# A change to a kernel

A Trainium2 kernel in raw Bass. Each change is traced through the code before it is run; then its result is given, and at the end why.

## The inputs

From the reference program:

~~~python
D_MODEL = 1024
BATCH = 1
SEQ = 512
DEPTH = 1
N_META = 16
CHUNK = 128
ROPE_BASE = 10000.0
EPS = 1e-6
MLA_HEADS = 8
MLA_Q_LORA = 384
MLA_KV_LORA = 256
MLA_NOPE = 64
MLA_ROPE = 32
MLA_V = 64
MLA_QK = MLA_NOPE + MLA_ROPE
RET_HEADS = 8
RET_DK = 64
RET_DV = 128
PEER_HEADS = 8
PEER_NKEYS = 128
PEER_EXPERTS = PEER_NKEYS * PEER_NKEYS
PEER_DQ = 128
PEER_TOPK = 16
PEER_BLOCK = 256
IN_SIZES = (MLA_Q_LORA, MLA_KV_LORA, MLA_ROPE, RET_HEADS * RET_DK, RET_HEADS * RET_DK,
            RET_HEADS * RET_DV, RET_HEADS * RET_DV, D_MODEL, D_MODEL)
IN_WIDTH = sum(IN_SIZES)
GLA_HEADS = 4
GLA_DK = 64
GLA_DV = 128
GLA_GATE_RANK = 16
GLA_GATE_TAU = 16.0
GLA_CHUNK = 64
GLA_QK = GLA_HEADS * GLA_DK
GLA_V = GLA_HEADS * GLA_DV
ATTN_HEADS = 8
ATTN_HEAD_DIM = 64
ATTN_DIM = ATTN_HEADS * ATTN_HEAD_DIM
DILATED_PAIRS = ((128, 1), (512, 4), (2048, 16))
ATTN_BLOCK = 128
MIX_WIDTH = GLA_V + ATTN_DIM
IN_WIDTH_2 = sum(IN_SPLITS)
D_FF = 2816
CONV_WIDTH = 3
N_MOD = 6
def setup_inputs(seed=0):
    out = dict(first_inputs(seed))
    for name, value in second_inputs(seed + 1).items():
        if name != "x":
            out[name + "_2"] = value
    return out
def setup_inputs(seed=0):
    import zlib
    import numpy as np
    out = dict(_drawn_inputs(seed))
    spreads = {}
    factors = {'g_q_lora': 7.537,
     'g_kv_lora': 6.575,
     'g_qk_q': 7.953,
     'g_qk_k': 7.256,
     'g_ret_gn': 3.468,
     'norm1_g_2': 8.0,
     'gla_b_gate_2': 8.0,
     'gla_norm_g_2': 8.0,
     'q_norm_g_2': 8.0,
     'k_norm_g_2': 8.0,
     'norm2_g_2': 8.0,
     'conv_b_2': 8.0}
    for name, (base, spread) in spreads.items():
        noise = np.random.default_rng([zlib.crc32(name.encode()), seed]).standard_normal(out[name].shape)
        drawn = base * np.exp(spread * noise) if base else spread * noise
        out[name] = __import__('jax').numpy.asarray(drawn.astype(out[name].dtype))
    for name, factor in factors.items():
        out[name] = (out[name] * factor).astype(out[name].dtype)
    return out
~~~

## The kernel

This version passes the check below. Parts that the changes do not touch are left out, as marked.

~~~python
from contextlib import ExitStack
import numpy as np
import concourse.bass as bass
from concourse import mybir
from concourse.alu_op_type import AluOpType as ALU
ACT = mybir.ActivationFunctionType
AX = mybir.AxisListType
F32 = mybir.dt.float32
F32R = mybir.dt.float32r
U32 = mybir.dt.uint32
P = 128
D = 1024
KD = D // P
SEQ = 512
NT = SEQ // P
META = 16
KEYS = SEQ + META
EPS = 1e-6
NEG = -1e30
BANK = 512
MLA_H, MLA_QL, MLA_KVL, NOPE, ROPE, MLA_V = 8, 384, 256, 64, 32, 64
QK = NOPE + ROPE
# ... lines 23 to 25 left out
HALF = SEQ // 2
GLA_H, GLA_DK, GLA_DV, GLA_CHUNK, GLA_RANK, GLA_TAU = 4, 64, 128, 64, 16, 16.0
DIL_H, DIL_E = 8, 64
DFF = 2816
NF = DFF // P
def shape_constants():
# ... lines 32 to 51 left out
    col = np.arange(KEYS)[None, :]
    delta = META + 3 * P + p - col
    out["c_causal"] = np.where(delta >= 0, 0.0, NEG).astype(np.float32)[:, None, :].copy()
    delta = 3 * P + p - np.arange(SEQ)[None, :]
    mult = (delta <= 128).astype(int) + (delta % 4 == 0) + (delta % 16 == 0)
    scale = DIL_E ** -0.5
    bias = []
    for h in range(DIL_H):
        slope = 2.0 ** (-8.0 * (h + 1) / DIL_H)
        b = (-slope * delta + np.log(np.maximum(mult, 1))) / scale
# ... lines 62 to 73 left out
        self.engine, self.sem, self.n = engine, sem, 0
# ... lines 75 to 78 left out
class Phase:
# ... lines 80 to 94 left out
    def ps(self, name, shape, dt=F32):
        return self.stack.enter_context(self.nc.psum_tensor(f"{self.name}_{name}", list(shape), dt))
# ... lines 97 to 107 left out
    def __init__(self, raw, loads):
        self.raw, self.loads = raw, loads(raw)
class Tables:
    def __init__(self, ph, **tables):
        self.tiles = {name: ph.sb(name, shape) for name, (shape, _) in tables.items()}
        self.loads = [(self.tiles[name][:], src) for name, (_, src) in tables.items()]
    def __getitem__(self, name):
        return self.tiles[name]
def load_early(sp, sem, early):
    loads = [x for e in early for x in e.loads]
    for dst, src in loads:
        sp.dma_start(dst, src).then_inc(sem, 16)
    if loads:
# ... lines 121 to 126 stand in the diff
        fac = ph.sb("fac", [P, KD])
        ssq = ph.sb("ssq", [P, 5])
        ms = ph.sb("ms", [P, 5])
        rstd = ph.sb("rstd", [P, 5])
        half = ph.sb("half", [P, 5])
# ... lines 132 to 138 stand in the diff
        act_out, dve_out, hi_made, lo_made, ready, dve_link, pool_link = (
# ... lines 140 to 145 stand in the diff
            sp.dma_start(gain[:], gain_dram).then_inc(gained, 16)
            if load is not None:
                x_dram, meta_dram = load
                for t in range(NT):
                    sp.dma_start(resid[:, t, :], x_dram[t * P:(t + 1) * P, :]).then_inc(loaded[t], 16)
                sp.dma_start(meta[0:META, :], meta_dram).then_inc(loaded[NT], 16)
            load_early(sp, early_landed, early)
        @block.scalar
        def _(act):
            for i, (t, rows, col) in enumerate(tiles):
                if load is not None:
                    act.wait_ge(loaded[t], 16)
                act.activation(junk[0:rows, :], src(t, rows), ACT.Square, accum_out=ssq[0:rows, t:t + 1]).then_inc(sums, 1)
                act.wait_ge(sums, i + 1)
            act.wait_ge(ready, 1)
            for i, (t, rows, col) in enumerate(tiles):
# ... lines 162 to 169 stand in the diff
                act.wait_ge(dve_out, i + 1)
                act.activation(hs[:, 0, :, col:col + rows], whole[:, i % 2, :, 0:rows], ACT.Copy).then_inc(hi_made, 1)
        @block.gpsimd
        def _(pool):
            link = Link(pool, pool_link)
            link(pool.memset(half[:], -0.5))
            def split(i):
                t, rows, col = tiles[i]
                pool.wait_ge(hi_made, i + 1)
                pool.tensor_tensor(hs[:, 1, :, col:col + rows], whole[:, i % 2, :, 0:rows],
                                   hs[:, 0, :, col:col + rows].bitcast(F32), ALU.subtract).then_inc(lo_made, 1)
            for i, (t, rows, col) in enumerate(tiles):
                if i >= 3:
                    split(i - 3)
                pool.wait_ge(means, i + 1)
                pool.tensor_tensor(rstd[0:rows, t:t + 1], ms[0:rows, t:t + 1], half[0:rows, t:t + 1], ALU.pow).then_inc(roots, 1)
# ... lines 186 to 188 left out
        def _(dve):
            link = Link(dve, dve_link)
            dve.wait_ge(gained, 16)
            if mod is None:
                link(dve.memset(shift[:], 0.0))
                dve.tensor_copy(fac[:], gain[:]).then_inc(ready, 1)
            else:
                sc, sh = mod
                link(dve.tensor_copy(shift[:], sh))
                dve.scalar_tensor_tensor(fac[:], sc, 1.0, gain[:], ALU.add, ALU.mult).then_inc(ready, 1)
            dve.wait_ge(ready, 1)
            n = len(tiles)
            for i in range(n + 1):
                if i < n:
                    t, rows, col = tiles[i]
                    dve.wait_ge(sums, i + 1)
                    dve.tensor_scalar(ms[0:rows, t:t + 1], ssq[0:rows, t:t + 1], 1.0 / D, EPS, ALU.mult, ALU.add).then_inc(means, 1)
                    dve.wait_ge(roots, i + 1)
                    if i >= 2:
                        dve.wait_ge(turned, 2 * (i - 1))
                    dve.tensor_scalar(xn[0:rows, i % 2, :], src(t, rows), rstd[0:rows, t:t + 1], None, ALU.mult).then_inc(scaled, 1)
                if i >= 1:
                    t, rows, col = tiles[i - 1]
# ... lines 212 to 220 stand in the diff
            for i, (t, rows, col) in enumerate(tiles):
# ... lines 222 to 235 stand in the diff
def project(nc, name, hs, jobs, ring, early=()):
    RAW, CUT, AHEAD = KD, 4, 3
    with Phase(nc, name) as ph:
        raw = ring.raw
        cut = ph.sb("cut", [P, CUT, 2, BANK], F32R)
        acc = ph.ps("acc", [P, 8, BANK])
        landed = [ph.sem(f"landed{i}") for i in range(RAW)]
        early_landed, hi_made, lo_made, used, done, tok_out, feat_out = (
            ph.sem(n) for n in ("early_landed", "hi_made", "lo_made", "used", "done", "tok_out", "feat_out"))
        units = [(i, k) for i in range(len(jobs)) for k in range(KD)]
        outs = [(o[1] if o[0] == "tok" else o[2]) for _, o in jobs]
        first_out = np.cumsum([0] + [len(o) for o in outs]).tolist()
        left, n_tok, n_feat = [], 0, 0
        for i, (_, o) in enumerate(jobs):
# ... lines 250 to 261 left out
        def _(sp):
            for u, (i, k) in enumerate(units):
                if u < RAW:
                    continue
# ... lines 266 to 270 left out
        def _(pe):
            for u, (i, k) in enumerate(units):
# ... lines 273 to 276 left out
                for j, dst in enumerate(outs[i]):
# ... lines 278 to 281 left out
                    if out[0] == "tok":
                        rows, col, _ = dst
                        bank = acc[0:rows, o % 8, 0:n]
                        pe.matmul(bank, hs[:, 0, k, col:col + rows], hi[:, 0:n], start=first, stop=False)
                        pe.matmul(bank, hs[:, 0, k, col:col + rows], lo[:, 0:n], start=False, stop=False)
                        ins = pe.matmul(bank, hs[:, 1, k, col:col + rows], hi[:, 0:n], start=False, stop=last)
                    else:
                        c = slice(j * P, min((j + 1) * P, n))
                        bank = acc[0:c.stop - c.start, o % 8, :]
                        pe.matmul(bank, hi[:, c], hs[:, 0, k, 0:SEQ], start=first, stop=False)
                        pe.matmul(bank, hi[:, c], hs[:, 1, k, 0:SEQ], start=False, stop=False)
                        ins = pe.matmul(bank, lo[:, c], hs[:, 0, k, 0:SEQ], start=False, stop=last)
# ... lines 294 to 298 left out
        def _(dve):
            def copy_out(i):
                wd, out = jobs[i]
                if out[0] == "tok":
                    for j, (rows, col, dst) in enumerate(outs[i]):
                        o = first_out[i] + j
                        dve.wait_ge(done, o + 1)
                        dve.tensor_copy(dst, acc[0:rows, o % 8, 0:wd.shape[1]]).then_inc(tok_out, 1)
            for u, (i, k) in enumerate(units):
# ... lines 308 to 315 left out
        def _(act):
            def copy_out(i):
                out = jobs[i][1]
                if out[0] == "feat":
                    for j, dst in enumerate(outs[i]):
                        o = first_out[i] + j
                        act.wait_ge(done, o + 1)
                        act.activation(dst, acc[0:dst.shape[0], o % 8, :], out[1]).then_inc(feat_out, 1)
            for u, (i, k) in enumerate(units):
# ... lines 325 to 331 left out
                act.activation(cut[:, u % CUT, 0, 0:n], raw[:, u % RAW, 0:n], ACT.Copy).then_inc(hi_made, 1)
# ... lines 333 to 335 left out
def out_project(nc, name, actT, w_dram, kchunks, resid, ring, gate=None, out_dram=None):
    R = 2
    steps = kchunks // R
    with Phase(nc, name) as ph:
# ... lines 340 to 343 left out
        acc = ph.ps("acc", [P, 8, BANK])
# ... lines 345 to 362 left out
        def _(act):
            def split(r, i, first=False):
# ... lines 365 to 367 left out
                act.activation(acut[:, r, 0:1, :], actT[:, bass.ds(i * R + r, 1), :], ACT.Copy)
                act.activation(wcut[:, r, 0, :], raw[:, r, :], ACT.Copy).then_inc(hi_made, 1)
# ... lines 370 to 402 left out
        def _(dve):
# ... lines 404 to 408 left out
            for i in range(2 * NT):
                t, h = divmod(i, 2)
                dst = resid[:, t, h * BANK:(h + 1) * BANK]
                dve.wait_ge(done, i + 1)
                if gate is None:
                    dve.tensor_tensor(dst, acc[:, i, :], dst, ALU.add).then_inc(added, 1)
                else:
                    dve.tensor_tensor(tmp[:, i % 2, :], acc[:, i, :], gate[:, h * BANK:(h + 1) * BANK], ALU.mult).then_inc(gated, 1)
                    dve.wait_ge(gated, i + 1)
                    dve.tensor_tensor(dst, tmp[:, i % 2, :], dst, ALU.add).then_inc(added, 1)
def attention(nc, name, consts, qT, kT, v, vmeta, table, meta, scale, oT, early):
    ident = consts["ident"]
# ... lines 421 to 423 left out
    with Phase(nc, name) as ph:
# ... lines 425 to 431 left out
        S = ph.ps("S", [P, 2, 2 * BANK])
        T = ph.ps("T", [P, 2, BANK])
        M = ph.ps("M", [P, BANK])
        O = ph.ps("O", [P, BANK])
        early_landed, scores, biased, exped, inverted, normed, turned, turned_m, copied, copied_m, pv, out = (
            ph.sem(n) for n in ("early_landed", "scores", "biased", "exped", "inverted", "normed", "turned",
# ... lines 438 to 444 left out
        def _(pe):
# ... lines 446 to 456 left out
            def turn(u):
# ... lines 458 to 461 left out
                for j in range(n + 1):
                    ins = pe.transpose(T[:, u % 2, j * P:(j + 1) * P], prob[:, u % 3, meta + j * P:meta + (j + 1) * P], ident[:])
                ins.then_inc(turned, 1)
                if meta:
                    if n == 0 and h >= 1:
                        pe.wait_ge(copied_m, h)
                    pe.transpose(M[0:meta, n * P:(n + 1) * P], prob[:, u % 3, 0:meta], ident[:]).then_inc(turned_m, 1)
# ... lines 469 to 491 left out
        def _(dve):
            def bias(u):
# ... lines 494 to 499 left out
                dve.tensor_tensor_reduce(s[:, u % 3, 0:L], S[:, u % 2, 0:L], table[:, h % nh, off:off + L], -scale, 3e38,
                                         ALU.add, ALU.min, negmax[:, u:u + 1]).then_inc(biased, 1)
# ... lines 502 to 521 left out
        def _(act):
            def expo(u):
# ... lines 524 to 526 left out
                if u >= 3:
                    act.wait_ge(turned, u - 2)
                    if meta:
                        act.wait_ge(turned_m, u - 2)
                act.activation(prob[:, u % 3, 0:L], s[:, u % 3, 0:L], ACT.Exp, bias=negmax[:, u:u + 1], scale=-1.0,
                               accum_out=rsum[:, u:u + 1]).then_inc(exped, 1)
            def copy(u):
                h, n = units[u]
                act.wait_ge(turned, u + 1)
                if n == 0 and h >= 2:
                    act.wait_ge(pv, h - 1)
                act.activation(probT[:, h % 2, 0:n + 1, n * P:(n + 1) * P],
                               T[:, u % 2, 0:(n + 1) * P].rearrange("p (j q) -> p j q", q=P), ACT.Copy).then_inc(copied, 1)
                if meta and n == NT - 1:
                    act.wait_ge(turned_m, u + 1)
                    act.activation(probTm[0:meta, h % 2, :], M[0:meta, :], ACT.Copy).then_inc(copied_m, 1)
# ... lines 543 to 548 left out
def retention(nc, consts, rq, rk, rv, rgT, gain, rope, decay_dram, decay_meta_dram, early):
    ident = consts["ident"]
    H = RET_H
    with Phase(nc, "ret") as ph:
# ... lines 553 to 565 left out
        rstd = ph.sb("rstd", [P, H, NT])
        half = ph.sb("half", [P, NT])
        yn = a[:].rearrange("p s (n e) -> p s n e", n=NT)
        S = ph.ps("S", [P, 4, BANK])
        Y = ph.ps("Y", [P, 2, BANK])
        T = ph.ps("T", [P, 2, BANK])
        names = ("early_landed", "tables", "cosed", "swapped", "roped", "turned", "copied", "scored", "decayed", "pv",
                 "meaned", "rooted", "normed", "yturned", "gated", "dve_link", "pool_link")
        (early_landed, tables, cosed, swapped, roped, turned, copied, scored, decayed, pv, meaned, rooted, normed,
# ... lines 575 to 584 left out
        def _(pool):
            link = Link(pool, pool_link)
            link(pool.memset(half[:], -0.5))
            for i, (src, t, rows, dst, col) in enumerate(jobs):
                x, o = heads(src[0:rows, t, :]), heads(b[0:rows, i % 2, :])
# ... lines 590 to 595 left out
            for h in range(H):
                pool.wait_ge(meaned, h + 1)
                pool.tensor_tensor(rstd[:, h, :], var[:, h, :], half[:], ALU.pow).then_inc(rooted, 1)
        @block.vector
        def _(dve):
            link = Link(dve, dve_link)
            for i, (src, t, rows, dst, col) in enumerate(jobs):
                if i >= 2:
                    dve.wait_ge(turned, i - 1)
                x, o = heads(src[0:rows, t, :]), heads(a[0:rows, i % 2, :])
# ... lines 606 to 608 left out
                dve.tensor_tensor(a[0:rows, i % 2, :], a[0:rows, i % 2, :], b[0:rows, i % 2, :], ALU.add).then_inc(roped, 1)
# ... lines 610 to 619 left out
            def norm(h):
# ... lines 621 to 627 left out
                dve.tensor_scalar(var[:, h, :], mv[:, h, :, 1], EPS, None, ALU.add).then_inc(meaned, 1)
# ... lines 629 to 631 left out
                for n in range(NT):
                    ins = dve.tensor_scalar(yn[:, h % 2, n, :], Y[:, h % 2, n * P:(n + 1) * P], mv[:, h, n, 0:1], rstd[:, h, n:n + 1], ALU.subtract, ALU.mult)
                ins.then_inc(normed, 1)
            def gate(h):
                dve.wait_ge(yturned, h + 1)
                dve.scalar_tensor_tensor(rgT[:, h, :], T[:, h % 2, :], gain[:, h:h + 1], rgT[:, h, :], ALU.mult, ALU.mult).then_inc(gated, 1)
# ... lines 638 to 646 left out
        def _(act):
            for i, (src, t, rows, dst, col) in enumerate(jobs):
                act.wait_ge(turned, i + 1)
                act.activation(dst[:, :, col:col + rows], T[:, i % 2, :].rearrange("p (c q) -> p c q", q=P)[:, :, 0:rows], ACT.Copy).then_inc(copied, 1)
        @block.tensor
        def _(pe):
            for i, (src, t, rows, dst, col) in enumerate(jobs):
# ... lines 654 to 656 left out
                for c in range(4):
                    ins = pe.transpose(T[:, i % 2, c * P:c * P + rows], a[0:rows, i % 2, c * P:(c + 1) * P], ident[0:rows, 0:rows])
                ins.then_inc(turned, 1)
# ... lines 660 to 683 left out
            def turn(h):
# ... lines 685 to 687 left out
                for n in range(NT):
                    ins = pe.transpose(T[:, h % 2, n * P:(n + 1) * P], yn[:, h % 2, n, :], ident[:])
# ... lines 690 to 697 left out
def mla_prepare(nc, consts, cq, ckv, tables, qT, kT, v, early):
    ident = consts["ident"]
    H = MLA_H
    with Phase(nc, "mla") as ph:
        wq, wkv, rope = (tables[n] for n in ("wq", "wkv", "rope_mla"))
        gl = [tables["g_ql"][:, k:k + 1] for k in range(3)] + [tables["g_kvl"][:, k:k + 1] for k in range(2)]
        gqk = (tables["g_q"], tables["g_k"])
        ssq = ph.sb("ssq", [P, 9])
        ms = ph.sb("ms", [P, 9])
        rstd = ph.sb("rstd", [P, 9])
# ... lines 708 to 711 left out
        cn = ph.sb("cn", [P, 2, MLA_QL])
# ... lines 713 to 718 left out
        A = ph.ps("A", [P, 2, 2, BANK])
        T = ph.ps("T", [P, 2, 2, BANK])
        names = ("early_landed", "squares", "junked", "means", "roots", "scaled", "turned1", "copied1", "made", "filled",
                 "squared", "means8", "roots8", "normed", "swapped", "roped", "turned2", "copied2", "pool_link", "dve_link")
        (early_landed, squares, junked, means, roots, scaled, turned1, copied1, made, filled, squared, means8, roots8,
         normed, swapped, roped, turned2, copied2, pool_link, dve_link) = (ph.sem(n) for n in names)
        lat = [(cq[:, t, :], P, 3, cqT, t * P, 0) for t in range(NT)]
        lat += [(ckv[:, t, 0:MLA_KVL], P, 2, ckvT, t * P, 3) for t in range(NT)]
        lat += [(ckv[0:META, NT, 0:MLA_KVL], META, 2, ckvT, SEQ, 3)]
        jobs = [(0, t, P) for t in range(NT)] + [(1, t, P) for t in range(NT)] + [(1, NT, META)]
        block = ph.block()
        @block.sync
        def _(sp):
            load_early(sp, early_landed, early)
        @block.scalar
        def _(act):
# ... lines 735 to 740 stand in the diff
                if j >= 4:
                    act.wait_ge(turned2, j - 3)
                if which == 0:
                    for b in range(2):
                        ins = act.activation(x[0:rows, j % 4, 4 * b:4 * b + 4, :], A[0:rows, j % 2, b, 0:4 * QK].rearrange("p (h e) -> p h e", e=QK), ACT.Copy)
                else:
                    for b in range(2):
                        kv = A[0:rows, j % 2, b, :].rearrange("p (h e) -> p h e", e=NOPE + MLA_V)
                        act.activation(x[0:rows, j % 4, 4 * b:4 * b + 4, 0:NOPE], kv[:, :, 0:NOPE], ACT.Copy)
                        act.activation(v[0:rows, t, 4 * b * 64:(4 * b + 4) * 64].rearrange("p (h e) -> p h e", e=MLA_V), kv[:, :, NOPE:], ACT.Copy)
                    ins = act.activation(x[0:rows, j % 4, :, NOPE:], bc(ckv[0:rows, t, MLA_KVL:], 1, H), ACT.Copy)
                ins.then_inc(filled, 1)
                act.wait_ge(filled, j + 1)
# ... lines 754 to 756 left out
            def back(j):
                which, t, rows = jobs[j]
                act.wait_ge(turned2, j + 1)
                col = 0 if t == NT else t * P + META * which
                dst = (qT, kT)[which][:, :, col:col + rows]
                for b in range(2):
                    ins = act.activation(dst[:, 4 * b:4 * b + 4, :], T[0:QK, j % 2, b, :].rearrange("p (h q) -> p h q", q=P)[:, :, 0:rows], ACT.Copy)
# ... lines 764 to 770 left out
        def _(pool):
            link = Link(pool, pool_link)
            link(pool.memset(half[:], -0.5))
            for i, (src, rows, nch, dst, col, g) in enumerate(lat):
                pool.wait_ge(means, i + 1)
                pool.tensor_tensor(rstd[0:rows, i:i + 1], ms[0:rows, i:i + 1], half[0:rows, 0:1], ALU.pow).then_inc(roots, 1)
            e = ROPE // 2
            for j in range(len(jobs) + 1):
                if j < len(jobs):
                    which, t, rows = jobs[j]
                    pool.wait_ge(means8, j + 1)
                    pool.tensor_tensor(rstd8[0:rows, j, :], ms8[0:rows, j, :], half[0:rows, 0:H], ALU.pow).then_inc(roots8, 1)
                if j == 0:
                    continue
                which, t, rows = jobs[j - 1]
                pool.wait_ge(normed, j)
                for lo, hi in ((0, e), (e, 0)):
                    ins = pool.tensor_tensor(rb[0:rows, :, lo:lo + e], x[0:rows, (j - 1) % 4, :, NOPE + hi:NOPE + hi + e], bc(rope[0:rows, t, 1, lo:lo + e], 1, H), ALU.mult)
                ins.then_inc(swapped, 1)
# ... lines 790 to 811 stand in the diff
                link(dve.tensor_reduce(ss8[0:rows, j, :], sq[0:rows, j % 2, :].rearrange("p (h e) -> p h e", e=QK), AX.X, ALU.add))
                dve.tensor_scalar(ms8[0:rows, j, :], ss8[0:rows, j, :], 1.0 / QK, EPS, ALU.mult, ALU.add).then_inc(means8, 1)
            def normalise(j):
                which, t, rows = jobs[j]
                xj = x[0:rows, j % 4]
                dve.wait_ge(roots8, j + 1)
                link(dve.tensor_tensor(xj, xj, bc(rstd8[0:rows, j, :], 2, QK), ALU.mult))
                dve.tensor_tensor(xj, xj, bc(gqk[which][0:rows, :], 1, H), ALU.mult).then_inc(normed, 1)
                dve.wait_ge(normed, j + 1)
                link(dve.tensor_tensor(ra[0:rows], xj[:, :, NOPE:], bc(rope[0:rows, t, 0, :], 1, H), ALU.mult))
                dve.wait_ge(swapped, j + 1)
                dve.tensor_tensor(xj[:, :, NOPE:], ra[0:rows], rb[0:rows], ALU.add).then_inc(roped, 1)
            for j in range(len(jobs) + 1):
# ... lines 825 to 829 left out
        def _(pe):
            for i, (src, rows, nch, dst, col, g) in enumerate(lat):
                pe.wait_ge(scaled, i + 1)
                if i >= 2:
                    pe.wait_ge(copied1, i - 1)
                for k in range(nch):
                    ins = pe.transpose(T[:, i % 2, 0, k * P:k * P + rows], cn[0:rows, i % 2, k * P:(k + 1) * P], ident[0:rows, 0:rows])
                ins.then_inc(turned1, 1)
            pe.wait_ge(copied1, len(lat))
            def make(j):
# ... lines 840 to 842 left out
                srcT, w, nch, n = ((cqT, wq, 3, 4 * QK), (ckvT, wkv, 2, BANK))[which]
                for b in range(2):
                    for k in range(nch):
                        ins = pe.matmul(A[0:rows, j % 2, b, 0:n], srcT[:, k, t * P:t * P + rows], w[:, k, b * n:(b + 1) * n],
                                        start=(k == 0), stop=(k == nch - 1))
                ins.then_inc(made, 1)
            def turn(j):
# ... lines 850 to 853 left out
                for h in range(H):
                    ins = pe.transpose(T[0:QK, j % 2, h // 4, (h % 4) * P:(h % 4) * P + rows], x[0:rows, j % 4, h, :], ident[0:rows, 0:rows])
# ... lines 856 to 864 left out
def merge(nc, oT, ygT, zaT, zrT, w_mla_dram, w_ret_dram, ring, early):
    KO, KY = 4, KD
    chunk_loads = merge_loads(w_mla_dram, w_ret_dram)
    with Phase(nc, "merge") as ph:
# ... lines 869 to 874 left out
        A = ph.ps("A", [P, 2, BANK])
        R = ph.ps("R", [P, 2, BANK])
# ... lines 877 to 881 left out
        def _(sp):
            for c in range(KD):
                if c < N:
                    continue
                sp.wait_ge(w_lo, c - N + 1)
                for dst, src in chunk_loads(raw, c):
                    sp.dma_start(dst, src).then_inc(landed[c % N], 16)
            load_early(sp, early_landed, early)
        @block.scalar
        def _(act):
            def split(c):
# ... lines 893 to 895 left out
                act.activation(wcut[:, c % N, 0], raw[:, c % N], ACT.Copy).then_inc(w_hi, 1)
            split(0)
            for k in range(KO + KY):
                act.activation(acut[:, 0, k, :], oT[:, k, :] if k < KO else ygT[:, k - KO, :], ACT.Copy).then_inc(a_hi, 1)
# ... lines 900 to 902 left out
        def _(pe):
            def product(bank, c, ks):
                for k in ks:
                    if c == 0:
                        pe.wait_ge(a_lo, k + 1)
                    pe.matmul(bank, wcut[:, c % N, 0, k, :], acut[:, 0, k, :], start=(k == ks[0]), stop=False)
                    pe.matmul(bank, wcut[:, c % N, 0, k, :], acut[:, 1, k, :], start=False, stop=False)
                    ins = pe.matmul(bank, wcut[:, c % N, 1, k, :], acut[:, 0, k, :], start=False, stop=(k == ks[-1]))
# ... lines 911 to 918 left out
        def _(dve):
# ... lines 920 to 927 left out
            for c in range(KD):
# ... lines 929 to 937 left out
                dve.tensor_tensor(zaT[:, c, :], t1[:, c % 2, :], t2[:, c % 2, :], ALU.add).then_inc(added, 1)
def up_loads(wq_dram):
    KU = KD // 2
    return lambda raw: [(raw[:, r, :, :], wq_dram[r // 2, :, KU * (r % 2):KU * (r % 2) + KU]) for r in range(8)]
def peer_up(nc, consts, half, xs, wq_dram, u_dram, keys_dram, iota_dram, act_buf, picksT, ring, early):
    ident = consts["ident"]
    C, KU = 4, KD // 2
# ... lines 945 to 958 left out
    with Phase(nc, f"up{half}") as ph:
        raw = ring.raw
        cut = ph.sb("cut", [P, CUT, 2, KU, P], F32R)
        acc = ph.ps("acc", [P, 2, BANK])
# ... lines 963 to 984 left out
        S = ph.ps("S", [P, 4, BANK])
        T = ph.ps("T", [P, BANK])
        landed = [ph.sem(f"landed{r}") for r in range(R)]
        names = ("early_landed", "loaded", "hi_made", "lo_pool", "lo_dve", "used", "out", "scored", "copied", "shiftd", "exped", "picked", "turned", "stored", "dve_link")
        early_landed, loaded, hi_made, lo_pool, lo_dve, used, out, scored, copied, shiftd, exped, picked, turned, stored, dve_link = (ph.sem(n) for n in names)
# ... lines 990 to 996 left out
        def _(sp):
            def load(r, i, src):
                ks = slice(KU * (r % 2), KU * (r % 2) + KU)
                sp.dma_start(raw[:, r], src[bass.ds(i * C + r // 2, 1), :, ks].rearrange("o p k e -> (o p) k e")).then_inc(landed[r], 16)
# ... lines 1001 to 1013 left out
        def _(act):
            def split(r, i, first=False):
# ... lines 1016 to 1019 left out
                act.activation(cut[:, r % CUT, 0], raw[:, r], ACT.Copy).then_inc(hi_made, 1)
            def query(c):
                act.wait_ge(used, 2 * c + 2)
                act.activation(act_buf[:, first_query + c:first_query + c + 1, :], acc[:, c % 2:c % 2 + 1, 0:HALF], ACT.Copy).then_inc(out, 1)
# ... lines 1024 to 1031 left out
            def copy_scores(t):
                act.wait_ge(scored, t + 1)
                for b in range(4):
                    side = b // 2
                    dst = s[:, t].rearrange("p (h c) k -> p h c k", h=H)[:, 4 * (b % 2):4 * (b % 2) + 4, side, :]
                    ins = act.activation(dst, S[:, b, :].rearrange("p (h k) -> p h k", h=4), ACT.Copy)
# ... lines 1038 to 1041 left out
            def store(t):
                act.wait_ge(turned, t + 1)
                ins = act.activation(picksT[:, :, t * P:(t + 1) * P], T[:, 0:3 * P].rearrange("p (j t) -> p j t", j=3), ACT.Copy)
# ... lines 1045 to 1073 left out
        def _(dve):
            link = Link(dve, dve_link)
            dve.wait_ge(loaded, 32)
            for t in range(TILES):
# ... lines 1078 to 1093 left out
                link(dve.tensor_tensor(cand, bc(best[:, :, 0, :], 3, K), bc(best[:, :, 1, :], 2, K), ALU.add))
# ... lines 1095 to 1121 left out
                if t >= 1:
                    dve.wait_ge(turned, t)
                for c in range(2):
                    dve.tensor_reduce(picks[:, 1 - c, :], hot[:, c], AX.X, ALU.add)
                dve.wait_ge(exped, t + 1)
                link(dve.tensor_reduce(den, ex, AX.X, ALU.add))
# ... lines 1128 to 1134 left out
        def _(pe):
            def unit(r, i, pool, first=False):
# ... lines 1137 to 1139 left out
                bank = acc[:, (r // 2) % 2, 0:HALF]
                for k in range(KU):
                    kx = KU * (r % 2) + k
                    pe.matmul(bank, cut[:, r % CUT, 0, k, :], xs[:, 0, kx, :], start=(kx == 0), stop=False)
                    pe.matmul(bank, cut[:, r % CUT, 0, k, :], xs[:, 1, kx, :], start=False, stop=False)
                    ins = pe.matmul(bank, cut[:, r % CUT, 1, k, :], xs[:, 0, kx, :], start=False, stop=(kx == KD - 1))
# ... lines 1146 to 1157 left out
            def turn(t):
# ... lines 1159 to 1161 left out
                for i in range(3):
                    ins = pe.transpose(T[:, i * P:(i + 1) * P], picks[:, i, :], ident[:])
                ins.then_inc(turned, 1)
# ... lines 1165 to 1179 left out
def peer_gate(nc, half, iota, picksT, act_buf, early):
# ... lines 1181 to 1185 left out
    with Phase(nc, f"gate{half}") as ph:
# ... lines 1187 to 1191 left out
        acc = ph.ps("acc", [P, R, BANK])
# ... lines 1193 to 1220 left out
        def _(act):
            def squares(r, n, first=False):
                if not first:
                    act.wait_ge(done, n - R + 1)
                for g in range(G // 2):
                    t = n * G + G // 2 + g
                    ins = act.activation(square[:, r, g, :], iota[:], ACT.Square, bias=e1T[:, bass.ds(t, 1)], scale=-1.0)
                ins.then_inc(squared, 1)
            def hots(r, n):
                act.wait_ge(squared, n + 1)
                for g in range(G // 2):
                    t = n * G + G // 2 + g
                    ins = act.activation(hot1[:, r, G // 2 + g, :], square[:, r, g, :], ACT.Relu, bias=gateT[:, bass.ds(t, 1)], scale=minus[:, bass.ds(t, 1)])
                ins.then_inc(built_act, 1)
            act.wait_ge(negated, 1)
            squares(0, 0, first=True)
            for n in range(1, R):
                squares(n, n, first=True)
                hots(n - 1, n - 1)
            with act.Fori(1, steps) as i:
                for r in range(R):
                    squares(r, i * R + r)
# ... lines 1243 to 1282 left out
def peer_down(nc, half, v_dram, act_buf, resid, ring, c_dram, w_dram, b, mod):
# ... lines 1284 to 1288 left out
    with Phase(nc, f"down{half}") as ph:
# ... lines 1290 to 1296 left out
        Y = ph.ps("Y", [P, 4, BANK])
# ... lines 1298 to 1320 left out
        def _(act):
            def split(r, i, first=False):
                c, b = r // 2, r // 2 % 2
                if r % 2 == 0:
                    if not first or r >= CUT:
                        act.wait_ge(used, i * R + r - CUT + 2)
                    act.activation(acut[:, b, 0:1, :], act_buf[:, bass.ds(i * C + c, 1), :], ACT.Copy)
                if not first:
                    act.wait_ge(landed[r], i * 16)
                act.activation(vcut[:, r % CUT, 0, :], raw[:, r, :], ACT.Copy).then_inc(hi_made, 1)
# ... lines 1331 to 1338 left out
        def _(dve):
# ... lines 1340 to 1348 left out
            with dve.Fori(0, SUMS) as j:
                step(j + 1, range(R - 2))
                dve.wait_ge(ada_loaded, 16 * (j + 1))
                dve.tensor_tensor_reduce(junk[:], ada[:], cond[:], 1.0, 0.0, ALU.mult, ALU.add, total[:]).then_inc(summed, 1)
# ... lines 1353 to 1357 left out
            dve.tensor_tensor(part, part, b[:, half * SUMS:(half + 1) * SUMS], ALU.add).then_inc(shifted, 1)
            with dve.Fori(SUMS + 1, steps) as i:
                step(i)
            for h in range(2):
                dve.wait_ge(used, 2 * NKEYS - 1 + h)
                for t in range(2):
                    dst = resid[:, 2 * half + t, h * BANK:(h + 1) * BANK]
                    dve.tensor_tensor(dst, Y[:, 2 * t + h, :], dst, ALU.add).then_inc(added, 1)
        @block.tensor
        def _(pe):
            def unit(r, i, first=False, last=False):
                h, b = r % 2, r // 2 % 2
                pe.wait_ge(lo_made, i * R + r + 1)
                for t in range(2):
                    bank, rows = Y[:, 2 * t + h, :], slice(t * P, (t + 1) * P)
                    pe.matmul(bank, acut[:, b, 0, rows], vcut[:, r % CUT, 0, :], start=first, stop=False)
                    pe.matmul(bank, acut[:, b, 0, rows], vcut[:, r % CUT, 1, :], start=False, stop=False)
                    ins = pe.matmul(bank, acut[:, b, 1, rows], vcut[:, r % CUT, 0, :], start=False, stop=last)
# ... lines 1376 to 1399 left out
def first_mixer(nc, consts, resid, d):
    with Phase(nc, "m1") as ph:
# ... lines 1402 to 1411 left out
        with Phase(nc, "m1r") as ph2:
# ... lines 1413 to 1415 left out
            with Phase(nc, "m1h") as ph3:
# ... lines 1417 to 1422 left out
                x_tiles = lambda dst, a, b: [(P, t * P, dst[:, t, a:b]) for t in range(NT)]
                all_tiles = lambda dst, a, b: x_tiles(dst, a, b) + [(META, SEQ, dst[0:META, NT, a:b])]
# ... lines 1425 to 1450 left out
def dilated_prepare(nc, consts, aq, ak, gains, qT, kT, early):
    ident = consts["ident"]
    H = DIL_H
    with Phase(nc, "dp") as ph:
# ... lines 1455 to 1459 left out
        T = ph.ps("T", [P, 2, BANK])
        names = ("early_landed", "squared", "summed", "means", "roots", "normed", "turned", "copied", "pool_link")
        early_landed, squared, summed, means, roots, normed, turned, copied, pool_link = (ph.sem(x) for x in names)
        jobs = [(src, c, t) for c, src in enumerate((aq, ak)) for t in range(NT)]
# ... lines 1464 to 1468 left out
        def _(pool):
            link = Link(pool, pool_link)
            link(pool.memset(half[:], -0.5))
            for j in range(len(jobs)):
                pool.wait_ge(means, j + 1)
                pool.tensor_tensor(rstd8[:, j, :], ms8[:, j, :], half[:], ALU.pow).then_inc(roots, 1)
        @block.scalar
        def _(act):
            for j in range(len(jobs) + 2):
                if j < len(jobs):
                    src, c, t = jobs[j]
                    if j >= 2:
                        act.wait_ge(summed, j - 1)
                    act.activation(sq[:, j % 2, :], src[:, t, :], ACT.Square).then_inc(squared, 1)
                if j >= 2:
                    src, c, t = jobs[j - 2]
                    act.wait_ge(turned, j - 1)
                    act.activation((qT, kT)[c][:, :, t * P:(t + 1) * P], T[:, j % 2, :].rearrange("p (c q) -> p c q", q=P), ACT.Copy,
                                   scale=gains[c][:, 0:1]).then_inc(copied, 1)
        @block.vector
        def _(dve):
            for j in range(len(jobs) + 1):
                if j < len(jobs):
                    dve.wait_ge(squared, j + 1)
                    dve.tensor_reduce(ss8[:, j, :], sq[:, j % 2, :].rearrange("p (h e) -> p h e", e=DIL_E), AX.X, ALU.add).then_inc(summed, 1)
                    dve.wait_ge(summed, j + 1)
                    dve.tensor_scalar(ms8[:, j, :], ss8[:, j, :], 1.0 / DIL_E, EPS, ALU.mult, ALU.add).then_inc(means, 1)
                if j >= 1:
                    src, c, t = jobs[j - 1]
                    x = src[:, t, :].rearrange("p (h e) -> p h e", e=DIL_E)
                    dve.wait_ge(roots, j)
                    dve.tensor_tensor(x, x, bc(rstd8[:, j - 1, :], 2, DIL_E), ALU.mult).then_inc(normed, 1)
        @block.tensor
        def _(pe):
            for j, (src, c, t) in enumerate(jobs):
# ... lines 1504 to 1506 left out
                for k in range(4):
                    ins = pe.transpose(T[:, j % 2, k * P:(k + 1) * P], src[:, t, k * P:(k + 1) * P], ident[:])
                ins.then_inc(turned, 1)
def gla(nc, consts, qkT, v, lowT, grT, tables, mixT, mod, rows, early):
    ident = consts["ident"]
    H, C = GLA_H, GLA_CHUNK
    NC = SEQ // C
    with Phase(nc, "gla") as ph:
# ... lines 1515 to 1530 left out
        ssq = ph.sb("ssq", [P, NT, H])
        ms = ph.sb("ms", [P, NT, H])
        rstd = ph.sb("rstd", [P, NT, H])
        half = ph.sb("half", [P, H])
        on = ph.sb("on", [P, 2, H, P])
        S = ph.ps("S", [P, 2, BANK])
        O = ph.ps("O", [P, 2, BANK])
        U = ph.ps("U", [P, 4, BANK])
        names = ("early_landed", "widened", "rows_turned", "rows_done", "logits", "absed", "mined", "exped", "logged", "decays", "relative", "e1_done", "e2_done", "e3_done",
                 "e4_done", "kl_done", "ready", "turned", "copied", "updates", "stated", "scored", "masked", "attended",
                 "squares", "means", "roots", "normed", "oturned", "gated", "dve_link", "pool_link", "junked")
        (early_landed, widened, rows_turned, rows_done, logits, absed, mined, exped, logged, decays, relative, e1_done, e2_done, e3_done, e4_done, kl_done, ready,
         turned, copied, updates, stated, scored, masked, attended, squares, means, roots, normed, oturned, gated,
# ... lines 1544 to 1554 left out
        def _(pool):
            link = Link(pool, pool_link)
            link(pool.memset(half[:], -0.5))
            for t in range(NT):
                pool.wait_ge(means, t + 1)
                pool.tensor_tensor(rstd[:, t, :], ms[:, t, :], half[:], ALU.pow).then_inc(roots, 1)
        @block.scalar
        def _(act):
# ... lines 1563 to 1567 left out
            act.activation(absz[:], absz[:], ACT.Exp, scale=-1.0).then_inc(exped, 1)
            act.wait_ge(exped, 1)
            act.activation(absz[:], absz[:], ACT.Ln, bias=1.0).then_inc(logged, 1)
            for i in range(4):
                act.wait_ge(rows_turned, i + 1)
                act.activation(rows[:, i // 2, (i % 2) * BANK:(i % 2 + 1) * BANK], U[:, i, :], ACT.Copy).then_inc(rows_done, 1)
            act.wait_ge(decays, 2)
            act.activation(e1[:], b[:], ACT.Exp, scale=1.0 / GLA_TAU).then_inc(e1_done, 1)
            act.wait_ge(relative, 1)
            act.activation(e4[:], dl[:], ACT.Exp, scale=1.0 / GLA_TAU).then_inc(e4_done, 1)
            act.wait_ge(relative, 2)
            act.activation(e2[:], dm[:], ACT.Exp, scale=1.0 / GLA_TAU).then_inc(e2_done, 1)
            act.activation(e3[:], dm[:], ACT.Exp, scale=-1.0 / GLA_TAU).then_inc(e3_done, 1)
            act.wait_ge(turned, 1)
            for i in range(2):
                ins = act.activation(klT[:, 2 * i:2 * i + 2, :], O[:, i, :].rearrange("p (t e) -> p t e", t=2), ACT.Copy)
            ins.then_inc(copied, 1)
            for t in range(NT):
                if t >= 1:
                    act.wait_ge(squares, t)
                act.wait_ge(attended, t + 1)
                for h in range(H):
                    ins = act.activation(junk[:, h, :], out_of(t, h), ACT.Square, accum_out=ssq[:, t, h:h + 1])
                ins.then_inc(squares, 1)
        @block.vector
        def _(dve):
# ... lines 1594 to 1598 left out
            for c in range(2):
                ins = dve.tensor_scalar(minz[:, c, :], S[:, c, :], bg[:, c:c + 1], 0.0, ALU.add, ALU.min)
# ... lines 1601 to 1604 left out
            for c in range(2):
                dve.tensor_tensor_scan(b[:, c, :], keep[:], minz[:, c, :], 0.0, ALU.mult, ALU.add).then_inc(decays, 1)
# ... lines 1607 to 1620 left out
            for n in range(1, NC):
                m = n - 1
                col = ((m // 2) % 2) * 2 * P
                for c in range(2):
                    up = U[:, (m % 2) * 2 + m // 4, col + c * P:col + (c + 1) * P]
                    ins = dve.scalar_tensor_tensor(st[:, n, c, :], st[:, m, c, :], e1[:, c, m * C + C - 1:m * C + C], up, ALU.mult, ALU.add)
# ... lines 1627 to 1636 left out
            def norm(t):
                dve.wait_ge(squares, t + 1)
                dve.tensor_scalar(ms[:, t, :], ssq[:, t, :], 1.0 / GLA_DV, EPS, ALU.mult, ALU.add).then_inc(means, 1)
                dve.wait_ge(roots, t + 1)
                if t >= 2:
                    dve.wait_ge(oturned, t - 1)
                for h in range(H):
                    ins = dve.tensor_scalar(on[:, t % 2, h, :], out_of(t, h), rstd[:, t, h:h + 1], None, ALU.mult)
# ... lines 1645 to 1658 left out
        def _(pe):
# ... lines 1660 to 1662 left out
            for i in range(4):
                pe.wait_ge(widened, 1 + i // 2)
                for j in range(4):
                    ins = pe.transpose(U[:, i, j * P:(j + 1) * P], wide[:, 4 * i + j, :], ident[:])
                ins.then_inc(rows_turned, 1)
            pe.wait_ge(kl_done, 1)
            for t in range(NT):
                for c in range(2):
                    ins = pe.transpose(O[:, t // 2, (t % 2) * 2 * P + c * P:(t % 2) * 2 * P + (c + 1) * P], kl[:, c, t * P:(t + 1) * P], ident[:])
            ins.then_inc(turned, 1)
            pe.wait_ge(copied, 1)
            pe.wait_ge(rows_done, 4)
            for n in range(NC - 1):
                r = slice(64 * (n % 2), 64 * (n % 2) + 64)
                col = ((n // 2) % 2) * 2 * P
                for h in range(H):
                    c0 = col + (h // 2) * P
# ... lines 1680 to 1704 left out
            def turn(t):
# ... lines 1706 to 1710 left out
                for h in range(H):
                    ins = pe.transpose(U[:, t % 2, h * P:(h + 1) * P], on[:, t % 2, h, :], ident[:])
# ... lines 1713 to 1723 left out
def ffn_up(nc, hs, w_dram, cw, cb, gT, ring, early):
    R = 2
    steps = NF // R
    with Phase(nc, "ffn") as ph:
# ... lines 1728 to 1731 left out
        acc = ph.ps("acc", [P, 2 * R, BANK])
# ... lines 1733 to 1746 left out
        def _(pe):
            def chunk(r, i):
                pe.wait_ge(lo_made, i * R + r + 1)
                for g in range(2):
                    bank = acc[:, 2 * r + g, :]
                    for k in range(KD):
                        pe.matmul(bank, cut[:, r, 0, g, k, :], hs[:, 0, k, :], start=(k == 0), stop=False)
                        pe.matmul(bank, cut[:, r, 0, g, k, :], hs[:, 1, k, :], start=False, stop=False)
                        ins = pe.matmul(bank, cut[:, r, 1, g, k, :], hs[:, 0, k, :], start=False, stop=(k == KD - 1))
# ... lines 1756 to 1763 left out
        def _(act):
            def split(r, i, first=False):
# ... lines 1766 to 1768 left out
                act.activation(cut[:, r, 0], raw[:, r], ACT.Copy).then_inc(hi_made, 1)
            def chunk(r, i, first=False):
# ... lines 1771 to 1774 left out
                for g in range(2):
                    ins = act.activation(u[:, r, g, :], acc[:, 2 * r + g, :], ACT.Identity, bias=cb[:, bass.ds(c * 2 + g, 1)],
                                         scale=cw[:, bass.ds(c * 6 + g * 3 + 2, 1)])
# ... lines 1778 to 1820 left out
        rows = ph.sb("rows", [P, 2, D])
# ... lines 1822 to 1865 left out
def program(nc, d, out, stop=9):
    Phase.past = []
    with Phase(nc, "all") as ph:
        resid = ph.sb("resid", [P, NT, D])
        ident = ph.sb("ident", [P, P])
        mod = ph.sb("mod", [P, 6 * KD])
        consts = {"ident": ident}
        with Phase(nc, "c") as ph2:
# ... lines 1874 to 1876 left out
            def _(sp):
                sp.dma_start(ident[:], d["c_ident"]).then_inc(s, 16)
# ... lines 1879 to 1932 left out
~~~

## The check

Each version is built for the chip and then run in the instruction-level simulator with its race detector on. The run must end, and the outputs must be finite and agree with the reference within bounds. A version can fail by a data race, a semaphore race, a deadlock, NaN or inf, wrong values, a read of memory that it has not written, or a refusal by the build. The simulator fills memory that was never written with NaN and refuses most reads of bytes that still belong to an earlier tile.

## Change 1, to the kernel above

~~~diff
--- before.py
+++ after.py
@@ -121,6 +121,7 @@
         sp.wait_ge(sem, 16 * len(loads))
 def norm_transpose(nc, name, consts, resid, hs, gain_dram, meta=None, mod=None, load=None, tokens=range(NT), early=()):
     ident = consts["ident"]
+    ACT_CHUNKS = 2
     with Phase(nc, name) as ph:
         gain = ph.sb("gain", [P, KD])
         shift = ph.sb("shift", [P, KD])
@@ -132,7 +133,7 @@
         junk = ph.ps("junk", [P, D])
         xn = ph.sb("xn", [P, 2, D])
         whole = ph.sb("whole", [P, 2, KD, P])
-        tp = ph.ps("tp", [P, 4, BANK])
+        tp = ph.ps("tp", [P, 6, BANK])
         loaded = [ph.sem(f"loaded{t}") for t in range(NT + 1)]
         early_landed, gained, sums, means, roots, scaled, turned = (
             ph.sem(n) for n in ("early_landed", "gained", "sums", "means", "roots", "scaled", "turned"))
@@ -140,6 +141,9 @@
             ph.sem(n) for n in ("act_out", "dve_out", "hi_made", "lo_made", "ready", "dve_link", "pool_link"))
         tiles = [(t, P, i * P) for i, t in enumerate(tokens)] + ([(NT, META, SEQ)] if meta is not None else [])
         src = lambda t, rows: resid[:, t, :] if t < NT else meta[0:META, :]
+        def turned_at(i, k, rows):
+            bank, j = (0, k) if k < ACT_CHUNKS else (1 + (k - ACT_CHUNKS) // 4, (k - ACT_CHUNKS) % 4)
+            return tp[:, 3 * (i % 2) + bank, j * P:j * P + rows]
         block = ph.block()
         @block.sync
         def _(sp):
@@ -162,8 +166,8 @@
                 act.wait_ge(turned, 2 * i + 1)
                 if i >= 2:
                     act.wait_ge(lo_made, i - 1)
-                for k in range(4):
-                    ins = act.activation(whole[:, i % 2, k, 0:rows], tp[:, (2 * i) % 4, k * P:k * P + rows], ACT.Identity,
+                for k in range(ACT_CHUNKS):
+                    ins = act.activation(whole[:, i % 2, k, 0:rows], turned_at(i, k, rows), ACT.Identity,
                                          bias=shift[:, k:k + 1], scale=fac[:, k:k + 1])
                 ins.then_inc(act_out, 1)
                 act.wait_ge(act_out, i + 1)
@@ -212,9 +216,8 @@
                     dve.wait_ge(turned, 2 * i)
                     if i >= 3:
                         dve.wait_ge(lo_made, i - 2)
-                    for k in range(4):
-                        ins = dve.tensor_scalar(whole[:, (i - 1) % 2, 4 + k, 0:rows], tp[:, (2 * i - 1) % 4, k * P:k * P + rows],
-                                                fac[:, 4 + k:5 + k], shift[:, 4 + k:5 + k], ALU.mult, ALU.add)
+                    for k in range(ACT_CHUNKS, KD):
+                        ins = dve.tensor_scalar(whole[:, (i - 1) % 2, k, 0:rows], turned_at(i - 1, k, rows), fac[:, k:k + 1], shift[:, k:k + 1], ALU.mult, ALU.add)
                     ins.then_inc(dve_out, 1)
         @block.tensor
         def _(pe):
@@ -222,14 +225,11 @@
                 pe.wait_ge(scaled, i + 1)
                 if i >= 2:
                     pe.wait_ge(act_out, i - 1)
-                for k in range(4):
-                    ins = pe.transpose(tp[:, (2 * i) % 4, k * P:k * P + rows], xn[0:rows, i % 2, k * P:(k + 1) * P], ident[0:rows, 0:rows])
-                ins.then_inc(turned, 1)
-                if i >= 2:
                     pe.wait_ge(dve_out, i - 1)
-                for k in range(4, 8):
-                    ins = pe.transpose(tp[:, (2 * i + 1) % 4, (k - 4) * P:(k - 4) * P + rows], xn[0:rows, i % 2, k * P:(k + 1) * P], ident[0:rows, 0:rows])
-                ins.then_inc(turned, 1)
+                for ks in (range(ACT_CHUNKS), range(ACT_CHUNKS, KD)):
+                    for k in ks:
+                        ins = pe.transpose(turned_at(i, k, rows), xn[0:rows, i % 2, k * P:(k + 1) * P], ident[0:rows, 0:rows])
+                    ins.then_inc(turned, 1)
 def project_loads(jobs):
     wd = jobs[0][0]
     return lambda raw: [(raw[:, k, 0:wd.shape[1]], wd[k * P:(k + 1) * P, :]) for k in range(KD)]
@@ -735,6 +735,11 @@
             for i, (src, rows, nch, dst, col, g) in enumerate(lat):
                 act.activation(sq[0:rows, 0, 0:nch * P], src, ACT.Square, accum_out=ssq[0:rows, i:i + 1]).then_inc(squares, 1)
                 act.wait_ge(squares, i + 1)
+            for i, (src, rows, nch, dst, col, g) in enumerate(lat):
+                act.wait_ge(turned1, i + 1)
+                for k in range(nch):
+                    ins = act.activation(dst[:, k, col:col + rows], T[:, i % 2, 0, k * P:k * P + rows], ACT.Copy, scale=gl[g + k])
+                ins.then_inc(copied1, 1)
             def front(j):
                 which, t, rows = jobs[j]
                 act.wait_ge(made, j + 1)
@@ -790,22 +795,18 @@
         @block.vector
         def _(dve):
             link = Link(dve, dve_link)
-            def evacuate(i):
-                src, rows, nch, dst, col, g = lat[i]
-                dve.wait_ge(turned1, i + 1)
-                for k in range(nch):
-                    ins = dve.tensor_scalar(dst[:, k, col:col + rows], T[:, i % 2, 0, k * P:k * P + rows], gl[g + k], None, ALU.mult)
-                ins.then_inc(copied1, 1)
-            for i, (src, rows, nch, dst, col, g) in enumerate(lat):
-                dve.wait_ge(squares, i + 1)
-                dve.tensor_scalar(ms[0:rows, i:i + 1], ssq[0:rows, i:i + 1], 1.0 / (nch * P), EPS, ALU.mult, ALU.add).then_inc(means, 1)
-                dve.wait_ge(roots, i + 1)
-                if i >= 2:
-                    dve.wait_ge(turned1, i - 1)
-                dve.tensor_scalar(cn[0:rows, i % 2, 0:nch * P], src, rstd[0:rows, i:i + 1], None, ALU.mult).then_inc(scaled, 1)
-                if i >= 1:
-                    evacuate(i - 1)
-            evacuate(len(lat) - 1)
+            for i in range(len(lat) + 1):
+                if i < len(lat):
+                    src, rows, nch, dst, col, g = lat[i]
+                    dve.wait_ge(squares, i + 1)
+                    dve.tensor_scalar(ms[0:rows, i:i + 1], ssq[0:rows, i:i + 1], 1.0 / (nch * P), EPS, ALU.mult, ALU.add).then_inc(means, 1)
+                if i == 0:
+                    continue
+                src, rows, nch, dst, col, g = lat[i - 1]
+                dve.wait_ge(roots, i)
+                if i >= 3:
+                    dve.wait_ge(turned1, i - 2)
+                dve.tensor_scalar(cn[0:rows, (i - 1) % 2, 0:nch * P], src, rstd[0:rows, i - 1:i], None, ALU.mult).then_inc(scaled, 1)
             def mean_square(j):
                 which, t, rows = jobs[j]
                 dve.wait_ge(squared, j + 1)
~~~

### Trace

1. Hunks in order.
 - `ACT_CHUNKS = 2` is added in `norm_transpose`.
 - PSUM `tp` grows from 4 to 6 banks.
 - `turned_at(i, k, rows)` is new and maps a chunk to a bank and a column.
 - ACT in `norm_transpose` now turns out chunks 0..1 instead of 0..3 into `whole`, then increments `act_out`.
 - DVE now takes chunks 2..7 instead of 4..7, with `fac` and `shift` columns 2..7, then increments `dve_out`.
 - PE: both `act_out` and `dve_out` waits now precede all transposes. The two `turned` increments follow groups of 2 and 6.
 - `mla_prepare` ACT: a new loop drains `T[:, i % 2, 0, ...]` into `cqT`/`ckvT` with `scale=gl[g + k]`, incrementing `copied1`.
 - `mla_prepare` DVE: `evacuate` is gone, and the `cn` write lags the `ms` write by one tile.

2. PSUM space. `junk` is [128, 1024] fp32, 4096 bytes or 2 banks. `tp` is 6 * 512 * 4 = 12288 bytes or 6 banks. The sum is 16384 bytes, exactly the 8 banks of a partition. Does an enclosing phase hold PSUM? `project` allocates `acc` of 8 banks, as do `out_project` and `gla` (S 2, O 2, U 4), so enclosing phases shared with those hold none. `peer_up` holds 2 + 4 + 1 = 7 banks, so its surroundings could hold at most one. No printed outer phase (`all`, `m1`) shows a PSUM tensor, though some outer lines are left out. The printed total fits.

3. `turned_at` by hand. k=0,1 give bank 0, columns 0 and 128. k=2..5 give bank 1, j=0..3, columns 0..511. k=6,7 give bank 2, j=0,1. With i odd the banks are 3, 4, 5. The largest index is 5 of 6, and the largest column end is 512. Nothing goes out of bounds and no output crosses a bank. With META, rows = 16 and each transpose writes columns j*128..j*128+15 on 128 partitions; the readers use the same `rows`, so no unwritten column is read. ACT, DVE and PE call the same function, so the mapping agrees.

4. Bank collisions within one tile. After k=0,1 PE raises `turned` to 2i+1, and ACT reads bank 3*(i%2) while PE writes banks +1 and +2. These are different banks. The k=5 and k=6 boundary does not matter, because DVE waits `turned` 2*i in its trip i (tile i-1), which means both groups of tile i-1 are done. ACT (bank 0 or 3) and DVE (banks 1,2 or 4,5) never share a bank. With 2 chunks in ACT's bank, a split at 4 is no longer assumed anywhere in the printed readers.

5. Reuse of a slot. PE tile 2 waits `act_out` >= 1 and `dve_out` >= 1: tile 0 drained by both. Tile 4 waits 3 and 3: tiles 0..2 drained, and tile 2 had slot 0. Both waits come before any transpose, so bank 0 and banks 1,2 are all covered. `xn` slot: DVE trip i waits `turned` >= 2*(i-1), which counts both groups of tile i-2. Two increments per tile remain, so the count still matches.

6. Does moving the `dve_out` wait ahead close a cycle? Tile 2: DVE trip 2 writes `xn` after `turned` >= 2, then evacuates tile 1 after `turned` >= 4. PE tile 2 needs `dve_out` >= 1, given in DVE trip 1. PE tile 1 needs no drain wait. Tile 4: `dve_out` >= 3 comes in DVE trip 3, and `scaled` 5 in trip 4, later. So `dve_out` is always already due by then. ACT tile 3 waits `turned` 7 and `lo_made` 2; Pool's `split(1)` runs in its trip 4 before `means` 5 and needs `hi_made` 2, which ACT gives in tile 1. DVE trip 4 evacuates tile 3 with `lo_made` >= 2, also from `split(1)`. For trip 4 to reach there it needs `roots` 5, which follows `split(1)`. No cycle exists. The trailing splits are left out and untouched.

7. `whole` writes. ACT covers k=0,1 and DVE covers 2..7, all eight. ACT's hi copy waits `act_out` i+1 and `dve_out` i+1. ACT tile i waits `lo_made` i-1 and DVE tile i-1 waits `lo_made` i-2, each the previous user of the slot. The columns `fac[:, 2:4]` and `shift[:, 2:4]` are newly read by DVE: `fac` is written whole and followed by `dve.wait_ge(ready, 1)`, and `shift` is wrapped in `link`. Only one tensor input is in PSUM, and the scalars are fp32 [P,1]. Legal.

8. MLA, ACT order. Nine squares run first with only self waits, then nine drains. Could PE or DVE be needed by the squares? No. Drain i waits `turned1` i+1; PE tile i waits `scaled` i+1 and, for i >= 2, `copied1` i-1.
 - DVE trip 0: `ms` 0.
 - Trip 1: `ms` 1, `roots` 1, `cn` slot 0 for tile 0.
 - Trip 3: tile 2 into slot 0 after `turned1` >= 1, tile 0 transposed.
 - Trip 5: tile 4 after `turned1` >= 3, tile 2 transposed.
 - Trip 9: tile 8, `roots` 9, `turned1` >= 7 (tile 6, same slot 0), 16 rows.
 The cn wait is exact. Trip 3 needs PE tile 0 only, and later tiles need ACT drains that need only earlier transposes. No cycle.

9. `roots` per tile: Pool waits `means` i+1 and writes column i; DVE reads column i-1 after `roots` i, written by Pool with that increment. `ms` columns differ. Closed.

10. The new ACT operands: PSUM fp32 input with 128 partitions, and `scale` a [128,1] table column. `dilated_prepare` uses the same form, `ACT.Copy` with `scale=gains[c][:, 0:1]`. The Trainium skill page on ScalarE gives `func(scale * in + bias)` with pointer operands, so the value equals the old multiply. Indices: cq uses g=0, k=0..2; ckv uses g=3, k=0..1, giving 3 and 4 of the 5 `gl` entries. Who loads the tables? The old DVE drain read them with no printed load wait, and its stream from `link = Link(...)` to the drain is fully visible. The load completes in a previous phase through `load_early`'s `sp.wait_ge`. Whether the phase end is a barrier lies in left-out lines.

11. Readers of `cqT`/`ckvT`: PE waits `copied1` >= 9 before `make`. ACT raises `copied1` once per tile on its last chunk, and the skill describes ScalarE's queue as strict FIFO. `T` is reused by `turn(j)`, behind the same `copied1` wait. `A` has banks apart from `T`. `front(0)` comes on ACT after all drains; its `made` needs `copied1` 9, which ACT has already given. `sq` slot 0 is rewritten later; the drains do not touch it. DVE now enters `mean_square` sooner, but it waits `squared`, which follows `filled` and so `made`. `cn` is not rewritten after the loop.

12. Weighing. Every changed wait matches its slot, counts keep their totals of 2 per tile and 9, and PSUM fills exactly 8 banks. The riskiest new access is PE's write to banks 3*(i%2)+1 and +2 for tile i against DVE's read of tile i-2, closed by `pe.wait_ge(dve_out, i - 1)`. The residual doubt is an unseen outer PSUM tensor. The forecast is that the version passes.

Verdict before the run: it passes the check (chance of passing: 90 in 100).

### Result

The version passed the check.

## Why change 1 passed

A near version failed with a data race:

~~~text
PsumBankConflict: PSUM bank conflict (core 0): Activation READ(n1_tp) and the earlier DVE READ(n1_tp) both use PSUM bank 2, partitions 0-31, and nothing orders them: the earlier instruction is DVE instruction #8 and engine Activation is only synchronized with DVE instructions through #4.
[cut]
~~~

From that version to this one:

~~~diff
--- before.py
+++ after.py
@@ -134,5 +134,5 @@
         xn = ph.sb("xn", [P, 2, D])
         whole = ph.sb("whole", [P, 2, KD, P])
-        tp = ph.ps("tp", [P, 4, BANK])
+        tp = ph.ps("tp", [P, 6, BANK])
         loaded = [ph.sem(f"loaded{t}") for t in range(NT + 1)]
         early_landed, gained, sums, means, roots, scaled, turned = (
@@ -142,4 +142,7 @@
         tiles = [(t, P, i * P) for i, t in enumerate(tokens)] + ([(NT, META, SEQ)] if meta is not None else [])
         src = lambda t, rows: resid[:, t, :] if t < NT else meta[0:META, :]
+        def turned_at(i, k, rows):
+            bank, j = (0, k) if k < ACT_CHUNKS else (1 + (k - ACT_CHUNKS) // 4, (k - ACT_CHUNKS) % 4)
+            return tp[:, 3 * (i % 2) + bank, j * P:j * P + rows]
         block = ph.block()
         @block.sync
@@ -165,5 +168,5 @@
                     act.wait_ge(lo_made, i - 1)
                 for k in range(ACT_CHUNKS):
-                    ins = act.activation(whole[:, i % 2, k, 0:rows], tp[:, (2 * i) % 4, k * P:k * P + rows], ACT.Identity,
+                    ins = act.activation(whole[:, i % 2, k, 0:rows], turned_at(i, k, rows), ACT.Identity,
                                          bias=shift[:, k:k + 1], scale=fac[:, k:k + 1])
                 ins.then_inc(act_out, 1)
@@ -215,6 +218,5 @@
                         dve.wait_ge(lo_made, i - 2)
                     for k in range(ACT_CHUNKS, KD):
-                        bank = tp[:, (2 * (i - 1) + k // 4) % 4, k % 4 * P:k % 4 * P + rows]
-                        ins = dve.tensor_scalar(whole[:, (i - 1) % 2, k, 0:rows], bank, fac[:, k:k + 1], shift[:, k:k + 1], ALU.mult, ALU.add)
+                        ins = dve.tensor_scalar(whole[:, (i - 1) % 2, k, 0:rows], turned_at(i - 1, k, rows), fac[:, k:k + 1], shift[:, k:k + 1], ALU.mult, ALU.add)
                     ins.then_inc(dve_out, 1)
         @block.tensor
@@ -225,10 +227,8 @@
                     pe.wait_ge(act_out, i - 1)
                     pe.wait_ge(dve_out, i - 1)
-                for k in range(4):
-                    ins = pe.transpose(tp[:, (2 * i) % 4, k * P:k * P + rows], xn[0:rows, i % 2, k * P:(k + 1) * P], ident[0:rows, 0:rows])
-                ins.then_inc(turned, 1)
-                for k in range(4, 8):
-                    ins = pe.transpose(tp[:, (2 * i + 1) % 4, (k - 4) * P:(k - 4) * P + rows], xn[0:rows, i % 2, k * P:(k + 1) * P], ident[0:rows, 0:rows])
-                ins.then_inc(turned, 1)
+                for ks in (range(ACT_CHUNKS), range(ACT_CHUNKS, KD)):
+                    for k in ks:
+                        ins = pe.transpose(turned_at(i, k, rows), xn[0:rows, i % 2, k * P:(k + 1) * P], ident[0:rows, 0:rows])
+                    ins.then_inc(turned, 1)
 def project_loads(jobs):
     wd = jobs[0][0]
~~~

`norm_transpose` now splits the chunks 2 to 6 between ACT and DVE. ACT starts on a tile after the first of its two `turned` increments and DVE after the second, and nothing orders their reads against each other. The new split could therefore most easily have broken where both drain one PSUM bank.

`turned_at` prevents this: `bank, j = (0, k) if k < ACT_CHUNKS else (1 + (k - ACT_CHUNKS) // 4, ...)`. ACT gets `tp` bank 0 or 3, and DVE gets 1, 2 or 4, 5. PE's `act_out` and `dve_out` waits cover reuse two tiles later.

The near version kept `tp[:, (2 * i) % 4, ...]` for ACT's chunks 0 and 1. Its DVE read chunks 2 and 3 from `tp[:, (2 * (i - 1) + k // 4) % 4, ...]`, where `k // 4` is 0, so it read the same bank at other columns. The message reports two reads of `n1_tp` in PSUM bank 2. That is likely `tp` bank 0 behind the two banks of `junk`, with both reads on one tile, though the message does not name the tile.

The deciding rule is in the message and in the Trainium skill's PSUM page: two engines on one bank and quadrant collide, read against read and at disjoint columns included. The page measures an error and wrong data for it on trn2; this kernel's chip behaviour is not run.

The trace in hindsight. The forecast was right. Step 4 decided it: "ACT (bank 0 or 3) and DVE (banks 1,2 or 4,5) never share a bank", which is the property that the near version lacked. Step 6 is too narrow: it argues with `roots` 5 and Pool's trip 4, which exist only in a call with five tiles. With `meta=None` and four tiles, `lo_made` 2 must come from the trailing splits in left-out lines. The other steps hold. Step 12 ranked PE's write against DVE's read as riskiest; the near run failed instead on the ACT and DVE reads that step 4 had closed. Step 2 inferred from `acc` and the other 8-bank phases that no outer phase holds PSUM; the pass settles that the 8 banks fit. Step 10 left the table load and the phase end to left-out lines, and step 11 leaned on unseen lines for `squared` following `filled`; the checker's pass found no fault in either.

To carry over. When a change moves the split of transposed chunks between ACT and DVE, list the PSUM bank of every chunk for each reader: two unordered reads of one bank and quadrant conflict even at disjoint columns, so the bank layout must move with the split, or a wait must order the two engines' reads.
